# A change to a kernel

A Trainium2 kernel in Tile. Each change is traced through the code before it is run; then its result is given, and at the end why.

## The inputs

From the reference program:

~~~python
D_MODEL = 1024
BATCH = 1
SEQ = 512
DEPTH = 2
GRID_W = 64
CTX_LEN = 256
D_MIX = 2 * D_MODEL
GROUP_W = D_MIX // 4
A_HEAD = 128
A_HEADS = GROUP_W // A_HEAD
A_CHUNK = 32
LB_FLOOR = 1e-30
B_HEADDIM = 64
B_HEADS = GROUP_W // B_HEADDIM
B_GROUPS = 2
B_STATE = 128
B_CONV = 4
XBC_W = GROUP_W + 2 * B_GROUPS * B_STATE
C_BLOCKS = 8
C_BLOCK = GROUP_W // C_BLOCKS
C_CONV = 4
C_POW = 8.0
D_HEAD = 128
D_HEADS = GROUP_W // D_HEAD
ROPE_BASE = 10000.0
SCAN_CHUNK = 64
CONV4_PAD = (2, 1)
D_FF = 2816
FFN_CONV = 3
ALPHA = (2 * DEPTH) ** 0.25
BETA = (8 * DEPTH) ** -0.25
EPS = 1e-6
IN_SPLITS = (GROUP_W,) * 5 + (GROUP_W, XBC_W, 2 * B_HEADS) + (GROUP_W,) * 2 + (GROUP_W,) * 4
D_IN = sum(IN_SPLITS)
kernel_name = "hybrid_hgrn2_ssd_rglru_retention_dit"
~~~

The reference program's inputs, by name, type and shape:

~~~text
x: float32 [1, 512, 1024]
c: float32 [1, 1024]
ctx: float32 [1, 256, 1024]
c_ctx: float32 [1024]
ada_w: float32 [2, 1024, 6144]
ada_b: float32 [2, 6144]
w_in: float32 [2, 1024, 7184]
hgrn_lb_logits: float32 [2, 2, 512]
hgrn_norm_w: float32 [2, 512]
ssm_conv_w: float32 [2, 4, 1024]
ssm_conv_b: float32 [2, 1024]
ssm_dt_bias: float32 [2, 2, 8]
ssm_a_log: float32 [2, 2, 8]
ssm_d: float32 [2, 8]
ssm_norm_w: float32 [2, 512]
lru_conv_w: float32 [2, 4, 512]
lru_conv_b: float32 [2, 512]
lru_wa: float32 [2, 2, 8, 64, 64]
lru_ba: float32 [2, 2, 512]
lru_wi: float32 [2, 2, 8, 64, 64]
lru_bi: float32 [2, 2, 512]
lru_lambda: float32 [2, 2, 512]
ret_decay_logit: float32 [2, 2, 4]
w_out: float32 [2, 2048, 1024]
ln1_g: float32 [2, 1024]
ln1_b: float32 [2, 1024]
ffn_w_in: float32 [2, 1024, 5632]
ffn_conv_w: float32 [2, 3, 2816]
ffn_conv_b: float32 [2, 2816]
ffn_w_out: float32 [2, 2816, 1024]
ln2_g: float32 [2, 1024]
ln2_b: float32 [2, 1024]
~~~

## The kernel

This version passes the check below. Parts that the changes do not touch are left out, as marked.

~~~python
import re
from contextlib import ExitStack, contextmanager, nullcontext
import numpy as np
import concourse.bass as bass
import concourse.tile as tile
from concourse import mybir
from concourse._compat import with_exitstack
F32 = mybir.dt.float32
F32R = mybir.dt.float32r
U8 = mybir.dt.uint8
AF = mybir.ActivationFunctionType
ALU = mybir.AluOpType
D_MODEL = 1024
SEQ = 512
CTX = 256
DEPTH = 2
T = SEQ + CTX
NCH = T // 128
D_FF = 2816
NHID = D_FF // 128
GRID_W = 64
ROPE_BASE = 10000.0
ALPHA = (2 * DEPTH) ** 0.25
EPS = 1e-6
LB_FLOOR = 1e-30
ADD, SUB, MULT, MIN, MAX = ALU.add, ALU.subtract, ALU.mult, ALU.min, ALU.max
OFF = dict(a_q=0, a_i=512, a_fw=1024, a_bw=1536, a_g=2048, b_z=2560, b_x=3072, b_B=3584, b_C=3840,
           b_dt=4096, c_x=4112, c_g=4624, d_q=5136, d_k=5648, d_v=6160, d_g=6672)
WQ = 544
WSP = 7
T3W = 774
MIXF, PRJF = 1.0, 1.35
PROJ = "pC0 pC1 pA0 gA0 gA1 pA1 gC0 gC1 pB0 pBB pBC pB1 gB0 gB1 pD0 pD1 gD0 gD1 OC OA OB".split()
MIX = [s.split() for s in ("C0 C1 A0 A1 BC B0 B1 D0 D1",)]
SLOTS = dict(t3=32, s1=7, ss=16, pm=5)
def _small_layout():
    out, pos = [], 0
    for name, n in SMALL_COLS + SMALL_ROWS:
        out.append((name, pos, pos + n))
        pos += n
    return out, pos
SMALL_COLS = [("ln1_g", 8), ("ln1_b", 8), ("ln2_g", 8), ("ln2_b", 8), ("ssm_conv_w", 32), ("ssm_conv_b", 8),
              ("lru_conv_w", 16), ("lru_conv_b", 4), ("lru_ba", 8), ("lru_bi", 8), ("lru_lambda", 8),
              ("ffn_conv_w", 66), ("ffn_conv_b", 22), ("hgrn_lb_logits", 16)]
SMALL_ROWS = [("ret_decay_logit", 8), ("ssm_dt_bias", 16), ("ssm_a_log", 16), ("ssm_d", 8)]
SMALL, SMALL_W = _small_layout()
DIRECT = ["x", "ctx", "ada_w", "ada_b", "w_in", "hgrn_norm_w", "ssm_norm_w", "w_out", "ln1_g", "ln1_b", "ln2_g",
          "ln2_b", "ffn_w_in", "ffn_w_out"]
def host_arrays(inputs):
    out = {n: np.ascontiguousarray(inputs[n]) for n in DIRECT}
    col = lambda a: a.reshape(-1, 128).T
    small = []
    for l in range(DEPTH):
        parts = [col(inputs[n] if n == "hgrn_lb_logits" else inputs[n][l]) for n, _ in SMALL_COLS]
        parts += [np.tile(inputs[n][l].reshape(1, -1), (128, 1)) for n, _ in SMALL_ROWS]
        small.append(np.concatenate(parts, axis=1))
    out["small"] = np.ascontiguousarray(np.stack(small))
# ... lines 58 to 67 left out
class Plan:
    def __init__(self, lives=None):
        self.count = {k: 0 for k in SLOTS}
        self.first = {k: [] for k in SLOTS}
        self.places = None
        self.peak = {}
        if lives is not None:
            self.places = {}
            for kind, spans in lives.items():
                last = [-1] * SLOTS[kind]
                out = []
                for a, b in spans:
                    j = min(range(len(last)), key=lambda i: last[i])
                    assert last[j] < a, f"{kind}: {sum(x >= a for x in last) + 1} tiles live at once"
                    out.append(j)
# ... lines 83 to 85 left out
    def tag(self, kind, nc):
        n = self.count[kind]
        self.count[kind] += 1
        self.first[kind].append(len(nc.cur_bb.bb.instructions))
        return f"{kind}_{n}" if self.places is None else f"{kind}_{self.places[kind][n]}"
    def name(self, kind, name):
        return f"{name}__{kind}{self.count[kind] - 1}"
    def finish(self, nc):
        if self.places is not None:
            return
        last = {}
        for n, i in enumerate(nc.cur_bb.bb.instructions):
            for kind, j in re.findall(r"__([a-z0-9]{2})(\d+)_", str(i)):
# ... lines 99 to 114 left out
SEGS = [(0, 256), (256, 768)]
LAT = [(256, 768)]
# ... lines 117 to 152 left out
def hybrid_backbone_kernel(ctx: ExitStack, tc: tile.TileContext, I: dict, out: bass.AP, plan):
    nc = tc.nc
    V, A, G, PE, SY = nc.vector, nc.scalar, nc.gpsimd, nc.tensor, nc.sync
    HP = tc.high_priority
    con = ctx.enter_context(tc.tile_pool(name="con", bufs=1))
    wrp = ctx.enter_context(tc.tile_pool(name="wrp", bufs=3))
    wsp = ctx.enter_context(tc.tile_pool(name="wsp", bufs=WSP))
    ubp = ctx.enter_context(tc.tile_pool(name="ubp", bufs=4))
    t3p = ctx.enter_context(tc.tile_pool(name="t3p", bufs=1))
    smp = ctx.enter_context(tc.tile_pool(name="smp", bufs=1))
    ppp = ctx.enter_context(tc.tile_pool(name="ppp", bufs=3, space=bass.MemoryType.PSUM))
    pmp = ctx.enter_context(tc.tile_pool(name="pmp", bufs=1, space=bass.MemoryType.PSUM))
    drp = ctx.enter_context(tc.tile_pool(name="drp", bufs=1, space=bass.MemoryType.DRAM))
    pools = dict(t3=t3p, s1=smp, ss=smp, pm=pmp)
    def slot(kind, shape, name, dtype=F32):
        return pools[kind].tile(shape, dtype, tag=plan.tag(kind, nc), name=plan.name(kind, name))
    def t3(name, dtype=F32):
        return slot("t3", [128, T3W], name, dtype)
    def pm(name="pm"):
        return slot("pm", [128, 512], name)
    def pp():
        return ppp.tile([128, 512], F32, tag="pp", name="pp")
    def sm(shape, name):
        n = int(np.prod(shape[1:]))
        t = slot("ss", [128, 32], name) if n <= 32 else slot("s1", [128, 256], name)
        t = t[0:shape[0], :n]
        return t.rearrange("p (a b) -> p a b", b=shape[2]) if len(shape) == 3 else t
    def after(x):
        return tc.issue_after(x.ins) if x is not None else nullcontext()
# ... lines 182 to 184 left out
    SY.dma_start(out=base, in_=I["base"])
# ... lines 186 to 190 left out
    hres = drp.tile([T, D_MODEL], F32, name="hres")
# ... lines 192 to 202 left out
    SY.dma_start(out=craw, in_=I["cond"].rearrange("p (k r) -> p k r", r=2))
# ... lines 204 to 206 left out
    class Weights:
        def __init__(self, parts, kt, gain=None):
# ... lines 209 to 211 left out
            with HP():
                for k0 in range(0, kt, 2 * kpp):
                    k1 = min(kt, k0 + 2 * kpp)
                    raw = wrp.tile([128, 2 * WQ], F32, tag="wr", name="wr")
                    rv = raw[:, :(k1 - k0) * n].rearrange("p (k n) -> p k n", n=n)
                    c0 = 0
                    for p in parts:
                        SY.dma_start(out=rv[:, :, c0:c0 + p.shape[1]],
                                     in_=p[k0 * 128:k1 * 128, :].rearrange("(k p) n -> p k n", p=128))
                        c0 += p.shape[1]
# ... lines 222 to 224 left out
                    for q0 in range(k0, k1, kpp):
                        m = (min(k1, q0 + kpp) - q0) * n
                        hi = wsp.tile([128, WQ], F32R, tag="wh", name="wh")
# ... lines 228 to 231 left out
                        self.t.append((hi, lo))
        def part(self, k, j):
            q = k % self.kpp
            return self.t[k // self.kpp][j][:, q * self.n:(q + 1) * self.n]
        def h(self, k):
            return self.part(k, 0)
        def l(self, k):
            return self.part(k, 1)
    wunit = Weights
    def proj_T(w, u, rng, evac):
        uh, ul = u
        for ct in range(w.n // 128):
            cs = slice(ct * 128, (ct + 1) * 128)
            for t0, t1 in rng:
                ps = pp()
                n = 0
                for k in range(8):
                    for a, b in ((w.l(k), uh), (w.h(k), ul), (w.h(k), uh)):
                        PE.matmul(ps[:, :t1 - t0], a[:, cs], b[k // 4][:, k % 4, t0:t1],
                                  start=n == 0, stop=n == 23)
                        n += 1
# ... lines 253 to 258 stand in the diff
        for c in toks:
            ts = slice(c * 128, (c + 1) * 128)
            ps = pp()
            n = 0
            for k in range(8):
                for a, b in ((ul, w.h(k)), (uh, w.l(k)), (uh, w.h(k))):
                    PE.matmul(ps[:, :nn], a[k // 4][:, k % 4, ts], b, start=n == 0, stop=n == 23)
                    n += 1
            with HP():
                evac(c, ps)
            yield 2.6
    modT = [con.tile([128, 6, 8, 2], F32, name=f"modT{l}") for l in range(DEPTH)]
    def ada_runs(grp):
        runs = []
        for j, (blk, c0) in enumerate(grp):
            if runs and runs[-1][1] == blk and runs[-1][2] + 256 * runs[-1][3] == c0:
                runs[-1][3] += 1
            else:
                runs.append([j, blk, c0, 1])
        return runs
    def ada_bias(l, grp):
        abn = sm([128, 256], "abn")
        for j, (blk, c0) in enumerate(grp):
            b0 = blk * 1024 + c0
            SY.dma_start(out=abn[32 * j:32 * j + 32, :], in_=I["ada_b"][l, b0:b0 + 256][None, :].broadcast_to([32, 256]))
# ... lines 284 to 291 left out
    def adaln(l, groups, bias=None):
        for grp in groups:
            ps = pm("ada")
            runs = ada_runs(grp)
            abn = bias
            for k in range(8):
                if len(runs) == 1:
                    raw = [wrp.tile([128, 2 * WQ], F32, tag="wr", name="wr")]
                else:
                    raw = [t3("adw") for _ in runs]
                for x, (j, blk, c0, n) in enumerate(runs):
                    front["SP"] = SY.dma_start(
                        out=raw[x][:, :n * 256], in_=I["ada_w"][l, k * 128:(k + 1) * 128,
                                                               blk * 1024 + c0:blk * 1024 + c0 + n * 256])
                with HP():
                    for x, (j0, blk, c0, n) in enumerate(runs):
# ... lines 308 to 310 left out
                if abn is None:
# ... lines 312 to 315 left out
            pt = pm("adat")
            for b in range(2):
                front["PE"] = PE.transpose(pt[:, b * 128:(b + 1) * 128], nat[:, b * 128:(b + 1) * 128], ident)
            for j, blk, c0, n in runs:
                k0 = c0 // 128
# ... lines 321 to 323 left out
                if blk in (2, 5):
                    for r in range(2):
                        SY.dma_start(out=gated[l, blk // 3, r, c0:c0 + 256 * n].rearrange("(j n) -> j n", j=n),
# ... lines 327 to 329 left out
    def params(l):
        st = {}
        PT = con.tile([128, SMALL_W], F32, name=f"PT{l}")
        SY.dma_start(out=PT, in_=I["small"][l])
# ... lines 334 to 392 left out
    def make_u(u, c, src, sc, sh):
# ... lines 394 to 396 left out
        for q in range(4):
            pt = pm("ut")
# ... lines 399 to 420 left out
    def projA(l, u, hf, dtr, st):
        st.update(l=l, hf=hf)
        win = I["w_in"][l]
        col = lambda nm: win[:, OFF[nm] + hf * 256:OFF[nm] + hf * 256 + 256]
        f2 = {(h, p): t3(f"f{h}{p}") for h in range(2) for p in range(2)}
        i = [t3(f"i{p}") for p in range(2)]
        def ev_i(c, ps):
            A.copy(v3(i[c // 3][:, :768], 256)[:, c % 3, :], ps[:, :256])
            if dtr is not None:
                A.copy(dtr[:, c, :], ps[:, 256:272])
        parts = [col("a_i")]
        if dtr is not None:
            parts.append(win[:, OFF["b_dt"]:OFF["b_dt"] + 16])
        yield from proj_N(wunit(parts, 8), u, range(6), ev_i)
        for d, nm in ((0, "a_fw"), (1, "a_bw")):
            def ev_f(ct, t0, t1, ps, d=d):
                A.copy(f2[ct, t0 // PW][:, d * PW:(d + 1) * PW], ps[:, :t1 - t0])
            yield from proj_T(wunit([col(nm)], 8), u, FULL2, ev_f)
        q = [t3(f"q{h}") for h in range(2)]
        def ev_q(ct, t0, t1, ps):
            A.copy(q[ct][:, t0:t1], ps[:, :t1 - t0])
        yield from proj_T(wunit([col("a_q")], 8), u, FULL2 if l == 0 else LAT, ev_q)
        st.update(f2=f2, i=i, q=q)
    def state_chain(Sin, d, dlt, dec, nparts=3):
        order = [0, 1, 2, 3, 4, 5] if d == 0 else [1, 0, 5, 4, 3, 2]
        for a, b in zip(order[:-1], order[1:]):
# ... lines 447 to 451 left out
    def prepA(st, prm):
# ... lines 453 to 455 left out
        with HP():
# ... lines 457 to 468 left out
    def mixA_head(st, prm, y, h):
# ... lines 470 to 479 left out
        def scores(p, lev):
            n, N = len(chs[p]), len(chs[p]) * 128
            sc = pm("sc")
# ... lines 483 to 487 left out
            elif lev < 6:
                ks = t3("kl")
                A.copy(ks[:, :N], strided(K[p], chs[p][0] % 3 * 128, [[2 * m, N // (2 * m)], [PW + m, 2], [1, m]]))
            for j, c in enumerate(chs[p]):
                for hs in range(2):
# ... lines 493 to 497 left out
                    elif lev < 6:
# ... lines 499 to 506 left out
            elif lev < 6:
# ... lines 508 to 515 left out
        def begin(p):
# ... lines 517 to 519 left out
            f, fo, _ = tot[p]
# ... lines 521 to 542 left out
        def states(p):
            kt = K[p][:, :768].rearrange("p (d c t) -> p d c t", d=2, c=3)
            ktn = t3("ktn")[:, :768].rearrange("p (d c t) -> p d c t", d=2, c=3)
            for d in range(2):
                pt = pm("ktT")
# ... lines 548 to 550 left out
            for d in range(2):
                last = 5 if d == 0 else 2
                ps = pm("dl")
# ... lines 554 to 572 left out
        for d in range(2):
            Sin.append(v3(t3(f"S{d}")[:, :768], 128))
# ... lines 575 to 579 left out
        for p in range(2):
            n, N = len(chs[p]), len(chs[p]) * 128
            yp = pm("yA")
            for j, c in enumerate(chs[p]):
                s = slice(j * 128, (j + 1) * 128)
                terms = [(sct[p][:, s], v3(i[p][:, :768], 256)[:, c % 3, h * 128:(h + 1) * 128])]
                if c != 0:
                    terms.append((Q[p][:, N + j * 128:N + (j + 1) * 128], Sin[0][:, c, :]))
                if c != 1:
                    terms.append((Q[p][:, j * 128:(j + 1) * 128], Sin[1][:, c, :]))
# ... lines 590 to 593 left out
    def head_stats(yp, n, y, chs, h, center):
        bs = sm([128, 3, 6], "bs")
        mv = sm([128, 3, 2], "mv")
        rs = sm([128, 3], "rs")
        for j in range(n):
            V.bn_stats(bs[:, j, :], yp[:, j * 128:(j + 1) * 128])
            V.bn_aggr(mv[:, j, :], bs[:, j, :])
# ... lines 601 to 614 left out
    def setupD(l, prm):
        st = dict(l=l)
        rope = t3("rope")
        SY.dma_start(out=rope[:, :768], in_=I["rope"])
# ... lines 619 to 621 left out
        SY.dma_start(out=cols, in_=I["ramps"][:, 512:514])
# ... lines 623 to 628 left out
        st.update(rope=rope, wc=wc)
        return st
    def setupDh(l, prm, hf):
        ramps = t3("ramps")
        SY.dma_start(out=ramps[:, :512], in_=I["ramps"][:, 0:512])
# ... lines 634 to 647 left out
    def projD(l, u, hf, stD, st):
        st.update(l=l, hf=hf)
        win = I["w_in"][l]
        col = lambda nm: win[:, OFF[nm] + hf * 256:OFF[nm] + hf * 256 + 256]
# ... lines 652 to 672 left out
        def transposed(nat, chunks, scale):
            outs = []
            for h in range(2):
                o = t3("dT")
                for p in range(2):
                    cc = [c for c in chunks if c // 3 == p]
                    pt = pm("dTp")
# ... lines 680 to 683 left out
                outs.append(o)
# ... lines 685 to 689 left out
        yield from proj_N(wunit([col("d_v")], 8), u, range(6), ev_v)
        kn = [t3(f"kn{p}") for p in range(2)]
        yield from proj_N(wunit([col("d_k")], 8), u, range(6), rope_evac(kn))
        kT = transposed(kn, range(6), 128.0 ** -0.5)
        qn = [t3(f"qn{p}") for p in range(2)]
        yield from proj_N(wunit([col("d_q")], 8), u, qch, rope_evac(qn))
        qT = transposed(qn, qch, 1.0)
        st.update(v=v, kn=kn, kT=kT, qT=qT, qch=qch)
    def statesD(st, stD, h):
# ... lines 699 to 704 left out
        for p in range(2):
            kw = t3("kw")[:, :768].rearrange("p (d c t) -> p d c t", d=2, c=3)
            for d in range(2):
# ... lines 708 to 710 left out
                ps = pm("dlD")
# ... lines 712 to 722 left out
        st["S", h] = Sin
    def mixD_head(st, stD, y, h):
        v, kT, qT, Sin = st["v"], st["kT"][h], st["qT"][h], st["S", h]
        for p in range(2):
# ... lines 727 to 734 left out
            sc = pm("scD")
# ... lines 736 to 741 left out
            yp = pm("yD")
            for j, c in enumerate(chs):
                s = slice(j * 128, (j + 1) * 128)
                terms = [(sct[:, s], v3(v[p][:, :768], 256)[:, c % 3, h * 128:(h + 1) * 128])]
                if c != 0:
                    terms.append((qi[:, s], Sin[0][:, c, :]))
                if c != 1:
                    terms.append((qi[:, N + j * 128:N + (j + 1) * 128], Sin[1][:, c, :]))
# ... lines 750 to 753 left out
    def conv_evac(pads, left):
        gap = left
        def ev(ct, t0, t1, ps):
            o = left + t0 + (gap if t0 >= CTX else 0)
            return A.copy(pads[ct][:, o:o + t1 - t0], ps[:, :t1 - t0])
        return ev
    def pad_tile(name, left, right):
        p = t3(name)
        G.memset(p[:, 0:left], 0.0)
        G.memset(p[:, left + CTX:left + CTX + left], 0.0)
        G.memset(p[:, left + T + left:left + T + left + right], 0.0)
        return p
    def conv(dst, pad, w, b, taps, gap, segs, compact=True):
        if len(segs) == 2:
# ... lines 768 to 772 left out
        for j in range(1, taps):
# ... lines 774 to 777 left out
            else:
                for t0, t1 in segs:
                    g = gap if t0 >= CTX else 0
                    V.scalar_tensor_tensor(out=dst[:, t0:t1], in0=pad[:, t0 + g + j:t1 + g + j], scalar=w(j),
                                           in1=acc[:, t0 + g:t1 + g], op0=MULT, op1=ADD)
    def prepB(l, prm, dtr):
        st = dict(l=l)
# ... lines 785 to 791 left out
        ps = pm("cum")
# ... lines 793 to 807 left out
        pt = pm("peT")
        PE.transpose(pt[:96, :128], pe.rearrange("p c h -> p (c h)"), ident)
        pr = sm([96, 128], "pr")
        V.tensor_copy(pr, pt[:96, :128])
        SY.dma_start(out=rowsd[l], in_=pr)
        st.update(dt=dt, pe=pe, eo=eo, wgt=wgt, etot=etot)
        return st
    def projB(l, u, nm, off, rng, st):
        pads = [pad_tile("pad", 2, 1) for _ in range(2)]
        c0 = OFF[nm] + off
        yield from proj_T(wunit([I["w_in"][l][:, c0:c0 + 256]], 8), u, rng, conv_evac(pads, 2))
        st["pads"] = pads
    def convB(st, prm, ct0, rng, keep):
        t0 = rng[0][0]
        for j in range(2):
            ct = ct0 + j
            o = t3("cvo")
            conv(o, st["pads"][j], lambda t: prm["ssm_conv_w"][:, t * 8 + ct:t * 8 + ct + 1],
                 prm["ssm_conv_b"][:, ct:ct + 1], 4, 2, rng)
# ... lines 827 to 829 left out
            keep.append(o)
            yield 4.0
    def mixB_group(l, g, stB, pB, prm, xT, y):
# ... lines 833 to 836 left out
        for c in range(6):
            s = slice(c * 128, (c + 1) * 128)
            pt = pm("xnT")
# ... lines 840 to 850 left out
        for d in range(2):
            order = [0, 1, 2, 3, 4, 5] if d == 0 else [1, 0, 5, 4, 3, 2]
            for a, b in zip(order[:-1], order[1:]):
# ... lines 854 to 856 left out
                ps = pm("dlB")
# ... lines 858 to 866 left out
        for c in (range(6) if l == 0 else range(2, 6)):
# ... lines 868 to 878 left out
            qk = pm("qkB")
# ... lines 880 to 890 left out
            yp = pm("yB")
            for h in range(4):
                PE.matmul(yp[:, h * 64:(h + 1) * 64], w[:, h, :], xc(c)[:, h * 64:(h + 1) * 64], start=True, stop=True)
            acc = sm([128, 256], "yacc")
            G.tensor_tensor(out=h64(acc), in0=h64(xc(c)),
                            in1=prm["ssd"][:, 4 * g:4 * g + 4, None].to_broadcast([128, 4, 64]), op=MULT)
            yi = pm("yiB")
            for d in range(2):
                if c == d:
                    continue
                PE.matmul(yi[:, d * 256:(d + 1) * 256], CT[:, s], Sin(d, c), start=True, stop=True)
                t = sm([128, 256], "yt")
                V.tensor_tensor(out=h64(t), in0=h64(yi[:, d * 256:(d + 1) * 256]),
                                in1=eo[:, c, hh[d], None].to_broadcast([128, 4, 64]), op=MULT)
                G.tensor_tensor(out=acc, in0=acc, in1=t, op=ADD)
            V.tensor_tensor(out=v3(y[c // 3][:, :768], 256)[:, c % 3, :], in0=yp[:, :256], in1=acc, op=ADD)
            yield 5.0
    def gatesC(l, ct):
        raw, gh, gl = t3("gw")[:, :512], t3("gwh", F32R)[:, :512], t3("gwl", F32R)[:, :512]
# ... lines 910 to 920 stand in the diff
            if t0 == rng[0][0]:
                gel.append(t3("gel"))
            A.copy(gel[-1][:, t0:t1], ps[:, :t1 - t0])
            if t1 == T:
                SY.dma_start(out=gcp[l, 2 * j + ct][:, rng[0][0]:T], in_=gel[-1][:, rng[0][0]:T])
        c0 = OFF["c_g"] + 256 * j
        yield from proj_T(wunit([I["w_in"][l][:, c0:c0 + 256]], 8), u, rng, ev)
    def mixC_gates(l, ct, st, prm, last):
        pad = st["pads"][ct % 2]
        with behind() if l == 0 else nullcontext():
            gh, gl = gatesC(l, ct)
        cx = t3("cx")
        conv(cx, pad, lambda t: prm["lru_conv_w"][:, t * 4 + ct:t * 4 + ct + 1], prm["lru_conv_b"][:, ct:ct + 1],
             4, 2, SEGS)
        ch, cl = t3("cxh", F32R)[:, :T], t3("cxl", F32R)[:, :T]
        hilo(ch, cl, cx[:, :T])
        yield 2.0
        ra, gi = [], []
        for ty, lst, bias in ((1, gi, prm["lru_bi"]), (0, ra, prm["lru_ba"])):
            for d in range(2):
                o = t3("cg")
                i0 = slice((d * 2 + ty) * 128, (d * 2 + ty) * 128 + 128)
                for t0, t1 in FULL2:
                    ps = pm("cgp")
                    for x, (a, b) in enumerate(((gh, cl), (gl, ch), (gh, ch))):
                        PE.matmul(ps[:, :t1 - t0], a[:, i0], b[:, t0:t1], start=x == 0, stop=x == 2)
                    with after(last):
                        sig = A.activation(o[:, t0:t1], ps[:, :t1 - t0], AF.Sigmoid,
                                           bias=bias[:, d * 4 + ct:d * 4 + ct + 1])
                lst.append(o)
# ... lines 951 to 963 left out
    def mixC_tile(l, ct, st, prm):
        cx, ra, gi, aa, sq = st["g", ct]
        hs = []
        for d in range(2):
# ... lines 968 to 984 left out
            hs.append(h)
            yield 6.0
        t0 = 0 if l == 0 else CTX
# ... lines 988 to 991 left out
    def pieces(c0, c1):
        for j, (a, b) in enumerate(PCS):
            lo, hi = max(a, c0), min(b, c1)
# ... lines 995 to 1010 left out
    def bc_rows(srcs, scale=None):
        ts = []
        for j, (a, b) in enumerate(PCS):
# ... lines 1014 to 1018 left out
            if scale is not None:
                V.tensor_scalar(out=t[:, :2 * w], in0=t[:, :2 * w], scalar1=scale, scalar2=None, op0=MULT)
            ts.append(tv)
# ... lines 1022 to 1026 left out
    def out_pass(S, lhs, w, kt, toks, unit, first):
        for c in toks:
# ... lines 1029 to 1035 left out
                    n += 1
            with HP():
                for j, lo, hi in pieces(unit * 512, unit * 512 + 512):
                    src = ps[:, lo - unit * 512:hi - unit * 512]
                    o = S.cols(c, lo, hi)
                    if first:
                        A.copy(o, src)
                    else:
                        V.tensor_tensor(out=o, in0=src, in1=o, op=ADD)
            yield kt * 3 * 512 / 2400.0
    def gate_residual(S, c, gcols, res_src, alpha):
        r = 1 if c < 2 else 0
        for j, lo, hi in pieces(0, 1024):
            o = S.cols(c, lo, hi)
            G.tensor_tensor(out=o, in0=o, in1=gcols(r, lo, hi), op=MULT)
            hr = t3("hr")[:, :hi - lo]
            SY.dma_start(out=hr, in_=res_src(c)[:, lo:hi])
            if alpha != 1.0:
                V.tensor_scalar(out=hr, in0=hr, scalar1=alpha, scalar2=None, op0=MULT)
# ... lines 1055 to 1061 stand in the diff
                gain = [(slice(lo - unit * 512, hi - unit * 512), gcols(0, lo, hi))
                        for j, lo, hi in pieces(unit * 512, unit * 512 + 512)]
            w = wunit([rows[:, unit * 512:(unit + 1) * 512]], kt, gain)
            for c in toks:
                ts = slice(c * 128, (c + 1) * 128)
                r = 1 if c < 2 else 0
                ps = pp()
                n = 0
                for k in range(kt):
                    ah, al = lhs(k)
                    for a, b in ((al, w.h(k)), (ah, w.l(k)), (ah, w.h(k))):
                        PE.matmul(ps, a[:, ts], b, start=n == 0, stop=n == 3 * kt - 1)
                        n += 1
                with HP():
                    if unit == 0:
                        bs[c] = sm([128, 4, 6], "lbs")
                    for j, (lo, hi) in enumerate(LNB):
                        if lo // 512 != unit:
                            continue
                        o = S.cols(c, lo, hi)
                        src = ps[:, lo - unit * 512:hi - unit * 512]
                        if gain is None:
                            t = t3("gtmp")[:, :hi - lo]
                            V.tensor_tensor(out=t, in0=src, in1=gcols(r, lo, hi), op=MULT)
                            (V if j == 3 else G).tensor_tensor(out=o, in0=o, in1=t, op=ADD)
                        else:
                            V.tensor_tensor(out=o, in0=src, in1=o, op=ADD)
                        V.bn_stats(bs[c][:, j, :], o)
                    if unit == 0:
                        continue
                    mv = sm([128, 2], "lmv")
                    V.bn_aggr(mv, bs[c].rearrange("p a b -> p (a b)"))
                    rsqrt(mv[:, 1:2], 1, EPS)
                    if fin is not None:
                        fin(c, mv[:, 0:1], mv[:, 1:2])
                        continue
                    nm = sm([128, 1], "lnm")
                    V.scalar_tensor_tensor(out=nm, in0=mv[:, 0:1], scalar=-1.0, in1=mv[:, 1:2], op0=MULT, op1=MULT)
                    for j, lo, hi in pieces(0, 1024):
# ... lines 1101 to 1107 stand in the diff
            G.tensor_tensor(out=t, in0=S.cols(c, lo, hi), in1=lnc(0, lo, hi), op=MULT)
            G.tensor_tensor(out=t, in0=t, in1=lnc(1, lo, hi), op=ADD)
            SY.dma_start(out=dst[:, lo:hi], in_=t)
    def hilo(dst_h, dst_l, src):
        A.copy(dst_h, src)
        V.tensor_tensor(out=dst_l, in0=src, in1=dst_h.bitcast(F32), op=SUB)
# ... lines 1114 to 1120 stand in the diff
        cur, mcur = None, [None] * len(streams)
        while proj or cur or any(streams) or any(mcur):
            for i, s in enumerate(streams):
                if mcur[i] is None and s and s[0][2] in done:
                    tm[i] = max(tm[i], done[s[0][2]])
                    mcur[i] = s.pop(0)
            if cur is None and proj and (proj[0][2] is None or proj[0][2] in done):
                if proj[0][2] is not None:
                    tp = max(tp, done[proj[0][2]])
                cur = proj.pop(0)
            ready = [i for i in range(len(streams)) if mcur[i] is not None]
            i = min(ready, key=lambda i: tm[i]) if ready else None
            if i is not None and (cur is None or tm[i] <= tp):
                step = next(mcur[i][1], None)
                if step is None:
                    done[mcur[i][0]] = tm[i]
                    mcur[i] = None
                else:
                    tm[i] += step * MIXF
            else:
                step = next(cur[1], None)
                if step is None:
                    done[cur[0]] = tp
# ... lines 1144 to 1151 stand in the diff
    acc = {(ct, j): pp() if (ct, j) != (1, 1) else pm("pp1") for ct in range(2) for j in range(2)}
    grps = [[(1, 512 * h), (1, 512 * h + 256), (0, 512 * h), (0, 512 * h + 256)] for h in range(2)]
    bias = [ada_bias(0, g) for g in grps]
    for h in range(2):
        if h == 0:
            x0 = [t3("x0") for c in range(6)]
            for c in range(6):
                SY.dma_start(out=x0[c][:, :512], in_=x_src(c)[:, h * 512:(h + 1) * 512])
        for _ in adaln(0, [grps[h]], bias[h]):
            pass
        if h == 1:
            x0 = [t3("x0") for c in range(6)]
            for c in range(6):
                SY.dma_start(out=x0[c][:, :512], in_=x_src(c)[:, h * 512:(h + 1) * 512])
        xT = [t3("xT")[:, :T] for k in range(4)]
        for k in range(4):
            for c0, c1 in ((2, 6), (0, 2)):
                pt = pm("xTp")
                for c in range(c0, c1):
                    PE.transpose(pt[:, (c - c0) * 128:(c - c0 + 1) * 128], x0[c][:, k * 128:(k + 1) * 128], ident)
                (A.copy if c0 else V.tensor_copy)(xT[k][:, c0 * 128:c1 * 128], pt[:, :(c1 - c0) * 128])
        if h == 0:
            w = wunit([I["w_in"][0][:, OFF["c_x"]:OFF["c_x"] + 256]], 8)
        for k in range(4):
            with HP():
                for r, (t0, t1) in ((1, (0, CTX)), (0, (CTX, T))):
                    V.tensor_scalar(out=xT[k][:, t0:t1], in0=xT[k][:, t0:t1], scalar1=modT[0][:, 1, 4 * h + k, r:r + 1],
# ... lines 1179 to 1182 left out
            for ct in range(2):
                for j, (t0, t1) in enumerate(SEGS):
                    cs = slice(ct * 128, (ct + 1) * 128)
                    kk = 4 * h + k
                    for n, (a, b) in enumerate(((w.l(kk), hi), (w.h(kk), lo), (w.h(kk), hi))):
                        PE.matmul(acc[ct, j][:, :t1 - t0], a[:, cs], b[:, t0:t1], start=kk == 0 and n == 0,
                                  stop=kk == 7 and n == 2)
    ev = conv_evac(padsC, 2)
    with HP():
        for ct in range(2):
            for j, (t0, t1) in enumerate(SEGS):
                front["ACT"] = ev(ct, t0, t1, acc[ct, j])
    first = list(front.values())
    with behind():
        masks = con.tile([128, 6, 64], U8, name="masks")
        mt = t3("mt")[:, :384]
        SY.dma_start(out=mt, in_=I["masks"])
        V.tensor_copy(masks.rearrange("p j t -> p (j t)"), mt)
        prm = [params(0)]
    def side0():
        prm.append(params(1))
        for k in ("c1", "fl"):
            prm[1][k] = prm[0][k]
        yield
        yield from adaln(0, whole((2, 3, 4, 5)))
    for l in range(DEPTH):
        P = prm[l]
        toks = range(6) if l == 0 else range(2, 6)
        segs = SEGS if l == 0 else LAT
        thirds = [(0, 256), (256, 512), (512, 768)][0 if l == 0 else 1:]
        win, wout = I["w_in"][l], I["w_out"][l]
        X = {}
        def gate_unit(grp, nm, hf):
            nw = None
            if grp == "A":
                nw = sm([128, 256], "nwA")
                SY.dma_start(out=nw, in_=I["hgrn_norm_w"][l][hf * 256:hf * 256 + 256][None, :].broadcast_to([128, 256]))
                V.tensor_scalar(out=nw, in0=nw, scalar1=0.5, scalar2=None, op0=MULT)
            gt = {}
            def ev(c, ps):
# ... lines 1223 to 1229 left out
                if nw is not None:
# ... lines 1231 to 1234 left out
            c0 = OFF[nm] + hf * 256
            for cost in proj_N(wunit([win[:, c0:c0 + 256]], 8), u, toks, ev):
# ... lines 1237 to 1241 left out
        def pA(hf):
            X["A", hf] = {}
            if hf == 0:
                X["dtr"] = con.tile([128, 6, 16], F32, tag="dtr", name=f"dtr{l}")
            yield from projA(l, u, hf, X["dtr"] if hf == 0 else None, X["A", hf])
        def mA(hf):
            y = [t3(f"yA{p}") for p in range(2)]
            yield from prepA(X["A", hf], P)
            for h in range(2):
                yield from mixA_head(X["A", hf], P, y, h)
            spill("A", hf, y)
        def pD(hf):
            if hf == 0:
                X["D"] = setupD(l, P)
            X["D", hf] = {}
            yield from projD(l, u, hf, X["D"], X["D", hf])
        def mD(hf):
            y = [t3(f"yD{p}") for p in range(2)]
            X["D", hf]["dd"] = setupDh(l, P, hf)
            for h in range(2):
                yield from statesD(X["D", hf], X["D"], h)
            for h in range(2):
                yield from mixD_head(X["D", hf], X["D"], y, h)
            spill("D", hf, y)
        segsC = SEGS if l == 0 else LAT
        def pB(nm, off, rng):
            X[nm, off] = {}
            yield from projB(l, u, nm, off, rng, X[nm, off])
        def mBc():
            X["B"] = prepB(l, P, X["dtr"])
            yield 6.0
            X["BT"], X["CT"] = [], []
            yield from convB(X["b_B", 0], P, 4, SEGS, X["BT"])
            yield from convB(X["b_C", 0], P, 6, segsC, X["CT"])
        def mB(g):
            xT = []
            yield from convB(X["b_x", 256 * g], P, 2 * g, SEGS, xT)
            y = [t3(f"yB{p}") for p in range(2)]
# ... lines 1280 to 1290 stand in the diff
        def mC(j):
            for i in range(2):
                X["lastC"] = yield from mixC_gates(l, 2 * j + i, X["C", j], P, X.get("lastC"))
                if j or i:
                    yield from mixC_tile(l, 2 * j + i - 1, X["C", (2 * j + i - 1) // 2], P)
            if j:
                yield from mixC_tile(l, 3, X["C", 1], P)
        gu = {(grp, hf): gate_unit(grp, nm, hf) for grp, nm in (("A", "a_g"), ("D", "d_g"), ("B", "b_z"))
              for hf in range(2)}
        def cat_nat(grp, alloc):
            hl = []
            if grp == "B":
                nwB = t3("nwB")
                SY.dma_start(out=nwB[:, :512], in_=I["ssm_norm_w"][l][None, :].broadcast_to([128, 512]))
            for hf in range(2):
                yy = []
                for p in range(2):
                    cc = [c for c in toks if c // 3 == p]
                    a, b = (cc[0] % 3) * 256, 768
# ... lines 1310 to 1313 left out
                    if grp == "B":
                        n = len(cc)
                        bs = sm([128, 3, 6], "bs")
                        mv = sm([128, 3, 2], "mv")
                        rs = sm([128, 3], "rs")
                        for j, c in enumerate(cc):
                            V.bn_stats(bs[:, j, :], y[:, (c % 3) * 256:(c % 3) * 256 + 256])
                            V.bn_aggr(mv[:, j, :], bs[:, j, :])
# ... lines 1322 to 1328 left out
                    yy.append(y)
                for j in range(2):
                    dh, dl_ = alloc(hf * 2 + j)
                    for p in range(2):
                        cc = [c for c in toks if c // 3 == p]
                        pt = pm("catT")
# ... lines 1335 to 1339 left out
                    hl.append((dh, dl_))
# ... lines 1341 to 1346 left out
        def cat_C(alloc):
            hl = []
            for ct in range(4):
                t0 = toks[0] * 128
                y, g = t3("cy"), t3("cgt")
                SY.dma_start(out=y[:, t0:T], in_=ycp[l, ct][:, t0:T])
                SY.dma_start(out=g[:, t0:T], in_=gcp[l, ct][:, t0:T])
                A.activation(g[:, t0:T], g[:, t0:T], AF.Gelu_apprx_tanh)
                G.tensor_tensor(out=y[:, t0:T], in0=y[:, t0:T], in1=g[:, t0:T], op=MULT)
                dh, dl_ = alloc(ct)
                hilo(dh[:, t0:T], dl_[:, t0:T], y[:, t0:T])
                hl.append((dh, dl_))
            return hl
        S = Rows("S1")
        def pO(grp, row0, alloc, first):
            hl = cat_nat(grp, alloc()) if grp != "C" else cat_C(alloc())
            yield 0.0
            for unit in range(2):
                w = wunit([wout[row0:row0 + 512, unit * 512:(unit + 1) * 512]], 4)
                yield from out_pass(S, lambda k: hl[k], w, 4, toks, unit, first)
        steps = dict(pC0=pC(0), pC1=pC(1), pA0=pA(0), pA1=pA(1), pB0=pB("b_x", 0, SEGS), pBB=pB("b_B", 0, SEGS),
                     pBC=pB("b_C", 0, segsC), pB1=pB("b_x", 256, SEGS), pD0=pD(0), pD1=pD(1), gC0=pCg(0), gC1=pCg(1),
                     OC=pO("C", 1024, lambda: t3_alloc, True), OA=pO("A", 0, ub_alloc, False),
                     OB=pO("B", 512, ub_alloc, False), C0=mC(0), C1=mC(1), A0=mA(0), A1=mA(1), BC=mBc(), B0=mB(0),
                     B1=mB(1), D0=mD(0), D1=mD(1))
# ... lines 1372 to 1381 stand in the diff
        for c in toks:
            gate_residual(S, c, adacols, res_src, ALPHA if l == 0 else 1.0)
        def fold(lg, lb, sc, sh, name):
            fs = con.tile([128, 2, 8, 2], F32, name=name)
            gb = P[lg][:, :, None].to_broadcast([128, 8, 2])
            bb = P[lb][:, :, None].to_broadcast([128, 8, 2])
            V.tensor_tensor(out=fs[:, 0], in0=sc, in1=gb, op=MULT)
            V.tensor_tensor(out=fs[:, 1], in0=sc, in1=bb, op=MULT)
            V.tensor_tensor(out=fs[:, 1], in0=fs[:, 1], in1=sh, op=ADD)
            return fs
        f1 = fold("ln1_g", "ln1_b", modT[l][:, 4], modT[l][:, 3], f"fs1{l}")
        ln1 = bc_rows([I["ln1_g"][l], I["ln1_b"][l]], ALPHA)
        u = new_u()
# ... lines 1395 to 1413 stand in the diff
                f = 2 * pr + j
                gt = t3("gt")
                conv(gt, pads[j], lambda t: P["ffn_conv_w"][:, t * NHID + f:t * NHID + f + 1],
                     P["ffn_conv_b"][:, f:f + 1], 3, 1, segs, compact=False)
                A.activation(gt[:, lo:hi], gt[:, lo:hi], AF.Gelu_apprx_tanh)
                gts.append(gt)
# ... lines 1420 to 1426 stand in the diff
                dh, dl_ = t3_alloc(0)
                hilo_segs(dh, dl_, gts[j])
                hid[2 * pr + j] = (dh, dl_)
        def hilo_segs(dh, dl_, gt):
            for t0, t1 in segs:
                g = 1 if t0 >= CTX else 0
                hilo(dh[:, t0:t1], dl_[:, t0:t1], gt[:, t0 + g:t1 + g])
        def ffn_out(bi):
            blk = blocks[bi]
            kt = len(blk)
            for unit in range(2):
# ... lines 1438 to 1445 stand in the diff
        if l == 0:
            drain(ada1)
        g2cols = bc_rows([gated[l, 1, 0, :], gated[l, 1, 1, :]])
        for c in toks:
            gate_residual(S2, c, g2cols, lambda c: hres[c * 128:(c + 1) * 128, :], 1.0)
        blk = blocks[-1]
        if l < DEPTH - 1:
            f2 = fold("ln2_g", "ln2_b", modT[l + 1][:, 1], modT[l + 1][:, 0], f"fs2{l}")
            ln2 = bc_rows([I["ln2_g"][l], I["ln2_b"][l]], ALPHA)
            u = new_u()
            def pair2(c):
                make_u(u, c, lambda t, b: S2.cols(t, b * 128, (b + 1) * 128), f2[:, 0], f2[:, 1])
            fin2 = None
        else:
            ln2 = bc_rows([I["ln2_g"][l], I["ln2_b"][l]])
            pair2 = None
            def fin2(c, mean, rstd):
                for j, lo, hi in pieces(0, 1024):
                    o = S2.cols(c, lo, hi)
                    if j == 2:
                        nm = sm([128, 1], "lnm")
                        V.scalar_tensor_tensor(out=nm, in0=mean, scalar=-1.0, in1=rstd, op0=MULT, op1=MULT)
                        A.activation(o, o, AF.Identity, bias=nm, scale=rstd)
                        G.tensor_tensor(out=o, in0=o, in1=ln2(0, lo, hi), op=MULT)
                        G.tensor_tensor(out=o, in0=o, in1=ln2(1, lo, hi), op=ADD)
                        SY.dma_start(out=out[0, (c - 2) * 128:(c - 1) * 128, lo:hi], in_=o)
                        continue
                    V.scalar_tensor_tensor(out=o, in0=o, scalar=mean, in1=ln2(0, lo, hi), op0=SUB, op1=MULT)
                    V.scalar_tensor_tensor(out=o, in0=o, scalar=rstd, in1=ln2(1, lo, hi), op0=MULT, op1=ADD)
                    SY.dma_start(out=out[0, (c - 2) * 128:(c - 1) * 128, lo:hi], in_=o)
# ... lines 1476 to 1483 stand in the diff
    from concourse.bass_utils import run_bass_kernel_spmd as _run
    nc = _bacc.Bacc("TRN2", target_bir_lowering=False, num_devices=1)
    arrays, aps = host_arrays({n: np.asarray(a) for n, a in inputs.items()}), {}
    for name, a in arrays.items():
        aps[name] = nc.dram_tensor(f"{name}_dram", a.shape, mybir.dt.from_np(a.dtype), kind="ExternalInput").ap()
    out = nc.dram_tensor("out_dram", (1, SEQ, D_MODEL), F32, kind="ExternalOutput").ap()
    plan = make_plan({n: (a.shape, mybir.dt.from_np(a.dtype)) for n, a in arrays.items()})
    with tile.TileContext(nc, schedule_with_timeline_sim=True) as tc:
        hybrid_backbone_kernel(tc, aps, out, plan)
    r = _run(nc, [{f"{n}_dram": a for n, a in arrays.items()}], core_ids=[0])
    return r.results[0]["out_dram"]
~~~

## The check

Each version is built for the chip and then run in the instruction-level simulator with its race detector on. The run must end, and the outputs must be finite and agree with the reference within bounds. A version can fail by a data race, a semaphore race, a deadlock, NaN or inf, wrong values, a read of memory that it has not written, or a refusal by the build. The simulator fills memory that was never written with NaN and refuses most reads of bytes that still belong to an earlier tile. Tile gives a tile its slot at its first write; tiles of one tag take their slots in the order in which the code first writes them, while other ready work may be reordered; a deadlock over slots is found when the kernel is built. The race detector takes semaphore waits and drains, with what follows from them, as order. Queue order serves between TensorE's matmuls and transposes, except in the row-tile case below; on another engine it does not order a compute instruction's write after an earlier compute instruction's read, whatever the distance. It also counts as data races, when nothing orders them, two engines on one PSUM bank and 32-partition quadrant, reads included; two matmuls from different row tiles of one tiling mode into one bank and quadrant; and two Pool instructions in which different Q7 cores both read or both write the same 16 partitions, the cores being counted from each operand's start partition. A wait on an engine's compute instruction covers its earlier compute instructions. Most reads of SBUF or PSUM bytes last written under another tensor's name are refused, padding included.

## Change 1, to the kernel above

~~~diff
--- before.py
+++ after.py
@@ -253,6 +253,10 @@
                 with HP():
                     evac(ct, t0, t1, ps)
                 yield 24 * max(t1 - t0, 256) / 2400.0
+    def proj_TT(ws, u, rng, evacs):
+        for t0, t1 in rng:
+            for w, evac in zip(ws, evacs):
+                yield from proj_T(w, u, [(t0, t1)], evac)
     def proj_N(w, u, toks, evac):
         uh, ul = u
         nn = w.n
@@ -910,11 +914,14 @@
         SY.dma_start(out=raw, in_=I["lru_w"][l, ct])
         hilo(gh, gl, raw)
         return gh, gl
-    def projC(l, u, j, st):
-        pads = [pad_tile("padC", 2, 1) for _ in range(2)]
-        c0 = OFF["c_x"] + 256 * j
-        yield from proj_T(wunit([I["w_in"][l][:, c0:c0 + 256]], 8), u, [(0, 256), (256, 512), (512, 768)], conv_evac(pads, 2))
-        st["pads"] = pads
+    THIRDS = [(0, 256), (256, 512), (512, 768)]
+    def projC(l, u, js, sts):
+        ws = []
+        for j, st in zip(js, sts):
+            st["pads"] = [pad_tile("padC", 2, 1) for _ in range(2)]
+            c0 = OFF["c_x"] + 256 * j
+            ws.append(wunit([I["w_in"][l][:, c0:c0 + 256]], 8))
+        yield from proj_TT(ws, u, THIRDS, [conv_evac(st["pads"], 2) for st in sts])
     def projCg(l, u, j, gel):
         rng = FULL2 if l == 0 else LAT
         def ev(ct, t0, t1, ps):
@@ -1055,7 +1062,7 @@
             G.tensor_tensor(out=o, in0=o, in1=hr, op=ADD)
     LNB = [(0, 384), (384, 512), (512, 768), (768, 1024)]
     def last_pass(S, lhs, rows, kt, toks, gcols, pair=None, fin=None):
-        bs = {}
+        bs, done = {}, []
         for unit in range(2):
             gain = None
             if toks[0] == 2:
@@ -1101,7 +1108,12 @@
                         o = S.cols(c, lo, hi)
                         A.activation(o, o, AF.Identity, bias=nm, scale=mv[:, 1:2])
                     if c % 2:
-                        pair(c - 1)
+                        if done:
+                            pair(done.pop())
+                        done.append(c - 1)
+        if pair is not None:
+            with HP():
+                pair(done.pop())
     def store_affine(S, c, lnc, dst):
         for j, lo, hi in pieces(0, 1024):
             t = t3("aff")[:, :hi - lo]
@@ -1114,7 +1126,7 @@
     def drain(g):
         for _ in g:
             pass
-    def interleave(proj, streams, side):
+    def interleave(proj, streams, side, side_from):
         proj, streams = list(proj), [list(s) for s in streams]
         done, tp = {}, 0.0
         tm = [0.0] * len(streams)
@@ -1144,8 +1156,9 @@
                     cur = None
                 else:
                     tp += step * PRJF
-                    if tp > 60.0:
+                    if tp > side_from:
                         next(side, None)
+        drain(side)
     x_src = lambda c: (I["ctx"][0, c * 128:(c + 1) * 128, :] if c < 2 else I["x"][0, (c - 2) * 128:(c - 1) * 128, :])
     u = new_u()
     padsC = [pad_tile("padC", 2, 1) for _ in range(2)]
@@ -1280,11 +1293,15 @@
             yield from mixB_group(l, g, X["B"], X, P, xT, y)
             spill("B", g, y)
         def pC(j):
-            X["C", j] = {}
-            if (l, j) == (0, 0):
-                X["C", 0]["pads"] = padsC
-            else:
-                yield from projC(l, u, j, X["C", j])
+            if l == 0:
+                X["C", j] = {}
+                if j == 0:
+                    X["C", 0]["pads"] = padsC
+                else:
+                    yield from projC(l, u, [1], [X["C", 1]])
+            elif j == 0:
+                X["C", 0], X["C", 1] = {}, {}
+                yield from projC(l, u, [0, 1], [X["C", 0], X["C", 1]])
         def pCg(j):
             X.setdefault("gel", [])
             yield from projCg(l, u, j, X["gel"])
@@ -1372,10 +1389,10 @@
         steps.update({f"g{grp}{hf}": g for (grp, hf), g in gu.items()})
         proj = [(n, steps[n], {"OC": "C1", "OA": "A1", "OB": "B1"}.get(n)) for n in PROJ]
         mix = [[(n, steps[n], "p" + n) for n in names] for names in MIX]
-        ada = side0() if l == 0 else iter(())
-        interleave(proj, mix, ada)
         if l == 0:
-            drain(ada)
+            interleave(proj, mix, side0(), 60.0)
+        else:
+            interleave(proj, mix, stores, 25.0)
         X["last"] = cat_nat("D", ub_alloc())
         adacols = bc_rows([gated[l, 0, 0, :], gated[l, 0, 1, :]])
         res_src = x_src if l == 0 else (lambda c: hres[c * 128:(c + 1) * 128, :])
@@ -1395,19 +1412,21 @@
         def pair1(c):
             make_u(u, c, lambda t, b: S.cols(t, b * 128, (b + 1) * 128), f1[:, 0], f1[:, 1])
         last_pass(S, lambda k: X["last"][k], wout[1536:2048, :], 4, toks, adacols, pair1)
-        for c in toks:
-            store_affine(S, c, ln1, hres[c * 128:(c + 1) * 128, :])
         S2 = Rows("S2")
         ada1 = adaln(1, whole(range(6))) if l == 0 else None
         fw_in, fw_out = I["ffn_w_in"][l], I["ffn_w_out"][l]
         blocks = [list(range(max(a, 0), a + 4)) for a in range(NHID % 4 - 4, NHID, 4)]
         hid = {}
-        def ffn_pair(pr):
-            sg = thirds if pr == 0 else segs
-            pads = [pad_tile("padF", 1, 1) for _ in range(2)]
-            for _ in proj_T(wunit([fw_in[:, pr * 256:pr * 256 + 256]], 8), u, sg, conv_evac(pads, 1)):
+        def ffn_gate(prs, rng):
+            ws, out = [], []
+            for pr in prs:
+                out.append([pad_tile("padF", 1, 1) for _ in range(2)])
+                ws.append(wunit([fw_in[:, pr * 256:pr * 256 + 256]], 8))
+            for _ in proj_TT(ws, u, rng, [conv_evac(pads, 1) for pads in out]):
                 if l == 0:
                     next(ada1, None)
+            return out
+        def ffn_up(pr, pads):
             gts = []
             lo, hi = (0, T + 1) if l == 0 else (CTX + 1, T + 1)
             for j in range(2):
@@ -1420,7 +1439,7 @@
             def ev_up(ct, t0, t1, ps):
                 g = 1 if t0 >= CTX else 0
                 V.tensor_tensor(out=gts[ct][:, t0 + g:t1 + g], in0=gts[ct][:, t0 + g:t1 + g], in1=ps[:, :t1 - t0], op=MULT)
-            for _ in proj_T(wunit([fw_in[:, D_FF + pr * 256:D_FF + pr * 256 + 256]], 8), u, sg, ev_up):
+            for _ in proj_T(wunit([fw_in[:, D_FF + pr * 256:D_FF + pr * 256 + 256]], 8), u, segs, ev_up):
                 if l == 0:
                     next(ada1, None)
             for j in range(2):
@@ -1438,8 +1457,16 @@
                 w = wunit([fw_out[blk[0] * 128:(blk[-1] + 1) * 128, unit * 512:(unit + 1) * 512]], kt)
                 drain(out_pass(S2, lambda k: hid[blk[k]], w, kt, toks, unit, bi == 0))
         done = 0
+        pads = {}
         for pr in range(NHID // 2):
-            ffn_pair(pr)
+            if pr == 0:
+                pads[0], pads[1] = ffn_gate([0, 1], thirds)
+            elif pr > 1:
+                pads[pr], = ffn_gate([pr], segs)
+            ffn_up(pr, pads.pop(pr))
+            if pr == 0:
+                for c in toks:
+                    store_affine(S, c, ln1, hres[c * 128:(c + 1) * 128, :])
             while done < len(blocks) - 1 and blocks[done][-1] < 2 * pr:
                 ffn_out(done)
                 done += 1
@@ -1476,8 +1503,7 @@
         last_pass(S2, lambda k: hid[blk[k]], fw_out[blk[0] * 128:(blk[-1] + 1) * 128, :], len(blk), toks, g2cols,
                   pair2, fin2)
         if l < DEPTH - 1:
-            for c in toks:
-                store_affine(S2, c, ln2, hres[c * 128:(c + 1) * 128, :])
+            stores = (store_affine(S2, c, ln2, hres[c * 128:(c + 1) * 128, :]) for c in range(2, 6))
     plan.finish(nc)
 def kernel(**inputs):
     import concourse.bacc as _bacc
~~~

### Trace

**Step 1. The hunks in order.**
- `proj_TT` is new. It loops token ranges outside and weight units inside, so several `Weights` objects are read in alternation. Touches `wsp` tags, PSUM tag `pp` (3 buffers) and `ubp`.
- `projC` takes lists. It makes all `padC` tiles and both weight units first, then calls `proj_TT` over `THIRDS`.
- `last_pass` delays `pair` by one pair and calls the last one after the loops.
- `interleave` gets `side_from` and drains `side` itself.
- `pC`: layer 0 is as before; in layer 1, `pC(0)` does both units and `pC(1)` yields nothing.
- The call of `interleave`: layer 0 with `side0()`, layer 1 with `stores`.
- The `ln1` stores move from after `last_pass` to after the first `ffn_up`.
- `ffn_pair` is split into `ffn_gate` and `ffn_up`; pairs 0 and 1 share one `ffn_gate` over `thirds`.
- `ffn_up` now always uses `segs`.
- The `ln2` stores become a generator over tokens 2 to 5, run inside layer 1.

**Step 2. `last_pass`.** Question: is any pair lost or made twice? In layer 0 `toks` is 0..5. At c=1 `done` becomes [0]. At c=3 `pair(0)` runs and `done` is [2]. At c=5 `pair(2)` runs and `done` is [4], and the end runs `pair(4)`. In layer 1, `pair1` runs for 2 and then 4. With `fin` given, `pair` is None and `if pair is not None` skips the tail. Every pair runs once, after its rows were normalised.

**Step 3. The lazy `ln2` stores.** Question: do `S2` and `ln2` still name layer 0's objects when the generator runs? The generator looks them up late, but `interleave(proj, mix, stores, 25.0)` ends with `drain(side)`, and layer 1's `S2 = Rows("S2")` and its `ln2 = bc_rows(...)` come later in the code. `store_affine` returns None, and `next(side, None)` merely advances the generator. Rows 0 and 1 of `hres` are no longer stored after layer 0, but layer 1 reads only `for c in toks` with `range(2, 6)`. The reads in `gate_residual` follow the drain, so the data are written first in code order, and Tile tracks the DRAM tile.

**Step 4. The moved `ln1` stores.** They run after `ffn_up(0)`. The first reader of those rows, `gate_residual(S2, ...)`, comes after the pair loop. The first `ffn_out` needs `blocks[0][-1]` = 1 < 2·pr, so pr = 1, also later. `S` is not altered in between by any printed line. The live ranges of the `t3` tiles grow; the total over 32 slots cannot be formed, because `Rows` and other parts are left out.

**Step 5. Weight tiles per unit.** A `wunit` with 256 columns and kt = 8: each tile is `wsp.tile([128, WQ], ...)` with WQ = 544, and `part` takes `q * self.n:(q + 1) * self.n`, so at most two k fit (512 of 544 columns). The line that sets `kpp` is left out, but this width bounds it to 2. `for q0 in range(k0, k1, kpp)` therefore makes at least 4 tiles of tag `wh` per unit. The pool has `bufs=WSP` = 7.

One unit takes 4 slots. Two units alive together take 8 of tag `wh`. The question is whether both units must be alive together.

**Step 6. The schedule in `ffn_gate([0, 1], thirds)`, layer 0.** `thirds` has three entries when l is 0. Call the units w0 (wh tiles 0..3) and w1 (wh tiles 4..7). The code order of the `pp` tiles, each one `ps = pp()` per ct, is:
- third 1: w0 ct0, w0 ct1, w1 ct0, w1 ct1
- third 2: w0 ct0, w0 ct1, w1 ct0, w1 ct1
- third 3: w0 ct0, w0 ct1, w1 ct0, w1 ct1

Each `proj_T` pass reads all k = 0..7 of its unit, hence all four of its tiles. w0's tile 0 is last read in third 3 by w0 ct1, and it is released only after every accessor. wh tiles 0..6 fill the seven slots, once earlier units are gone. wh tile 7, which is w1's k = 6 and 7, has to take a slot that w0 gives back, and none comes back before third 3 of w0.

**Step 7. Can reordering get w0's third 3 done first?** Tile may move ready work forward, so the order of the matmuls on TensorE is not by itself the end of it. The `pp` tag decides: tiles of one tag are first written in code order, and it has `bufs=3`.
- Third 1, w0 ct0 and ct1 finish and are evacuated.
- w1 ct0 is first written by its k = 0 matmul, since w1's first tile is present. It then stands at k = 6 without wh tile 7. It holds one bank.
- w1 ct1 likewise starts and stands. Two banks are held.
- Third 2, w0 ct0 and then ct1 pass one after the other through the third bank.
- Third 2, w1 ct0 must be first written next. It takes the third bank and stands at k = 6. All three banks are held.
- Third 2, w1 ct1 finds no bank, and w0's third 3 comes after it in the tag's order.

So w0's third 3 needs a `pp` bank that only w1 can free, and w1 needs wh tile 7, whose slot only w0's third 3 can free. The cycle closes. If the scheduler does not start the w1 groups early, the order is stricter and the cycle still stands.

**Step 8. Is there a way out?** The `lo` tiles are created in left-out lines; if they shared tag `wh`, the shortage would be greater. `pm` slots and the later `wunit` calls do not give wh slots back. With two thirds only, as layer 1's `thirds[1:]`, the third bank would let w0's second and last pass through and the shortage would resolve. With three, in layer 0, it does not. The old `ffn_pair` finished w0 over all ranges before w1 began, so its tiles came back one by one.

**Step 9. `projC` in layer 1.** It uses the same form with `THIRDS`, three ranges and two units, so the same cycle appears there, but later in the code than the layer 0 one.

**Step 10. Remaining places.** `pads.pop(pr)` finds entries for 0 and 1, and for each pr > 1 the entry made on the same trip. `ffn_up` with `segs` in layer 0 gives ranges of 256 and 512, within one bank of 512 fp32 values. `conv_evac(pads, 1)` places the thirds with the same gap rule as before, since 256 is the boundary in both. Nothing further here.

**Step 11. Weighing.** The stores, the delayed pairs and the generators close. The one certain fault is 8 weight tiles on 7 slots, joined to three `pp` banks over three ranges. It holds on every schedule and is first met in layer 0's `ffn_gate([0, 1], thirds)`. A space overflow of the `t3` plan remains possible but cannot be shown. The forecast is that the build finds a deadlock over slots.

Verdict before the run: it deadlocks (chance of passing: 6 in 100).

### Result

The version deadlocked.

~~~text
DeadlockException: Deadlock detected!
Tile padF__t3584_11021 (needed by I-11022, InstMemset from kernel.py::766) is waiting for a slot of tag 't3_20' of pool 't3p' (bufs=1); all of that tag's slots are held by S1__t3448_8557.
Tile padF__t3593_11359 (needed by I-11360, InstMemset from kernel.py::766) is waiting for a slot of tag 't3_1' of pool 't3p' (bufs=1); all of that tag's slots are held by padF__t3539_10023.
Tile wh_10047 (needed by I-10049, InstTensorCopy from kernel.py::230) is waiting for a slot of tag 'wh' (without tag= or offset=, a tile's tag is its name) of pool 'wsp' (bufs=7); all of that tag's slots are held by wh_10005, wh_10009, wh_10015, wh_10019, wh_10033, wh_10037, wh_10043.
Tile aff__t3559_10665 (needed by I-10666, InstTensorTensor from kernel.py::1120) is waiting for a slot of tag 't3_23' of pool 't3p' (bufs=1); all of that tag's slots are held by padF__t3537_9995.
Tile aff__t3560_10669 (needed by I-10670, InstTensorTensor from kernel.py::1120) is waiting for a slot of tag 't3_4' of pool 't3p' (bufs=1); all of that tag's slots are held by padF__t3538_9999.
Tile pp_10281 (needed by I-10282, InstMatmult from kernel.py::250) is waiting for a slot of tag 'pp' (without tag= or offset=, a tile's tag is its name) of pool 'ppp' (bufs=3); all of that tag's slots are held by pp_10121, pp_10153, pp_10249.
Tile wr_10511 (needed by I-10512, InstDMACopy from kernel.py::307) is waiting for a slot of tag 'wr' (without tag= or offset=, a tile's tag is its name) of pool 'wrp' (bufs=3); all of that tag's slots are held by wr_10041, wr_10465, wr_10475.
If the tiles on a line above must be live at the same time, raise bufs= for their tag or give some of them another tag.
  line 1517, in kernel: with tile.TileContext(nc, schedule_with_timeline_sim=True) as tc:
~~~

## Trying a fix

Steps 5 to 7 found it, and step 9 its twin in `projC`: `wh_10047` is the eighth weight tile, `wh_10005` to `wh_10043` hold all 7 slots, and `pp_10121`, `pp_10153`, `pp_10249` hold the 3 banks. An eighth slot cures both; one `wr` buffer likely pays for it.

~~~diff
--- before.py
+++ after.py
@@ -28,5 +28,5 @@
            b_dt=4096, c_x=4112, c_g=4624, d_q=5136, d_k=5648, d_v=6160, d_g=6672)
 WQ = 544
-WSP = 7
+WSP = 8
 T3W = 774
 MIXF, PRJF = 1.0, 1.35
@@ -156,5 +156,5 @@
     HP = tc.high_priority
     con = ctx.enter_context(tc.tile_pool(name="con", bufs=1))
-    wrp = ctx.enter_context(tc.tile_pool(name="wrp", bufs=3))
+    wrp = ctx.enter_context(tc.tile_pool(name="wrp", bufs=2))
     wsp = ctx.enter_context(tc.tile_pool(name="wsp", bufs=WSP))
     ubp = ctx.enter_context(tc.tile_pool(name="ubp", bufs=4))
~~~

Two units of 4 tiles then fit in code order, in both `ffn_gate` and `projC`, so no wait runs backwards. A `wr` tile takes 2 * 544 * 4 = 4352 bytes per partition, as do one `wh` and one likely equal `lo` tile, so space stays level. Printed code holds one `wr` tile at a time. The risks are a left-out user of `wrp` that needs three, or a numerical or race fault hidden so far; both look small. Chance of passing: 85 in 100.

The patched version passed the check.

The run confirms that eight `wh` slots and two `wr` buffers build and give right values; it was not made on a chip. The patch cures the fault and gives up the third raw-load buffer, not the alternation. "Printed code holds one `wr` tile at a time" is true of code order; the failing schedule held three. That the bytes balance rests on left-out `lo` lines. `projC` was not tested alone.

## Why change 1 failed

The rule that decides is that tiles of one tag are first written in code order, while a slot comes back only after its tile's last use. The first half comes from the check's statement; the second is how Tile releases a tile, after all its accessors. Before the change `ffn_pair` ran one gate unit over all its ranges before it built the next unit, so at most four `wh` tiles of gate weights had to live together.

On a chip. The build stops while the instructions are being ordered, so no program exists and nothing reaches a chip.

The trace in hindsight. Steps 5 to 7 decided it, and they hold: the count of tiles against slots, then the walk through the `pp` tag.

Step 5 bounds `kpp` by the tile width because its line is left out; the message's count supports it. Step 8's remark about the `lo` tiles was conditional. The `t3` doubt of step 4 is settled, since the patched version builds with the 32 slots unchanged. Step 9 named the same form in layer 1's `projC`; the patched version has eight slots there too, so its eight tiles fit, though no run isolated that place.

To carry over. When a change makes a loop alternate between several weight units inside token ranges, count the tiles of all units against the pool's `bufs`, then walk the PSUM tag in code order to see whether the group that frees a slot lies behind groups that need it.
